# A change to a kernel

A Trainium2 kernel in raw Bass. Each change is traced through the code before it is run; then its result is given, and at the end why.

## The inputs

From the reference program:

~~~python
D_MODEL = 1024
BATCH = 1
SEQ = 512
DEPTH = 2
DEC_BATCH = 8
DEC_SEQ = 8
PAST_LEN = 2048
PAGE_SIZE = 128
N_A_LAYERS = DEPTH // 2
N_B_LAYERS = DEPTH - N_A_LAYERS
D_FF = 2816
EXPAND = 2
D_INNER = EXPAND * D_MODEL
SSM_HEAD_DIM = 64
SSM_HEADS = D_INNER // SSM_HEAD_DIM
SSM_GROUPS = 4
SSM_D_STATE = 128
CONV_WIDTH = 4
CONV_DIM = D_INNER + 2 * SSM_GROUPS * SSM_D_STATE
D_IN_PROJ = D_INNER + CONV_DIM + SSM_HEADS
SSD_CHUNK = 128
WINDOW = 128
ATT_HEAD_DIM = 64
N_Q_HEADS = D_MODEL // ATT_HEAD_DIM
N_KV_HEADS = 4
Q_PER_KV = N_Q_HEADS // N_KV_HEADS
NORM_EPS = 1e-5
kernel_name = 'hybrid_ssd_swa_yoco_step'
_drawn_inputs = setup_inputs
def setup_inputs(seed: int = 0) -> dict:
    key = jax.random.key(seed)
    ks = iter(jax.random.split(key, 32))
    f32 = jnp.float32
    def nrm(shape, scale):
        return jax.random.normal(next(ks), shape, f32) * scale
    def gain(shape):
        return 1.0 + 0.05 * jax.random.normal(next(ks), shape, f32)
    dt0 = jnp.exp(jax.random.uniform(next(ks), (N_A_LAYERS, SSM_HEADS), f32,
                                     math.log(1e-3), math.log(1e-1)))
    return {
        'x_prompt': nrm((BATCH, SEQ, D_MODEL), 1.0),
        'x_sample': nrm((DEC_BATCH, DEC_SEQ, D_MODEL), 1.0),
        'state_ssm': nrm((N_A_LAYERS, DEC_BATCH, SSM_HEADS, SSM_HEAD_DIM, SSM_D_STATE), 0.1),
        'state_conv': nrm((N_A_LAYERS, DEC_BATCH, CONV_WIDTH - 1, CONV_DIM), 1.0),
        'cache_k_win': nrm((DEC_BATCH, WINDOW, N_KV_HEADS, ATT_HEAD_DIM), 1.0),
        'cache_v_win': nrm((DEC_BATCH, WINDOW, N_KV_HEADS, ATT_HEAD_DIM), 1.0),
        'ffn1_norm': gain((DEPTH, D_MODEL)),
        'ffn1_w_gu': nrm((DEPTH, D_MODEL, 2 * D_FF), D_MODEL ** -0.5),
        'ffn1_w_down': nrm((DEPTH, D_FF, D_MODEL), D_FF ** -0.5),
        'mix_norm': gain((DEPTH, D_MODEL)),
        'ffn2_norm': gain((DEPTH, D_MODEL)),
        'ffn2_w_gu': nrm((DEPTH, D_MODEL, 2 * D_FF), D_MODEL ** -0.5),
        'ffn2_w_down': nrm((DEPTH, D_FF, D_MODEL), D_FF ** -0.5),
        'ssm_w_in': nrm((N_A_LAYERS, D_MODEL, D_IN_PROJ), D_MODEL ** -0.5),
        'ssm_conv_w': jax.random.uniform(next(ks), (N_A_LAYERS, CONV_WIDTH, CONV_DIM), f32, -0.5, 0.5),
        'ssm_conv_b': nrm((N_A_LAYERS, CONV_DIM), 0.02),
        'ssm_dt_bias': dt0 + jnp.log(-jnp.expm1(-dt0)),
        'ssm_a_log': jnp.log(jax.random.uniform(next(ks), (N_A_LAYERS, SSM_HEADS), f32, 1.0, 16.0)),
        'ssm_d': gain((N_A_LAYERS, SSM_HEADS)),
        'ssm_gate_norm': gain((N_A_LAYERS, D_INNER)),
        'ssm_w_out': nrm((N_A_LAYERS, D_INNER, D_MODEL), D_INNER ** -0.5),
        'kv_norm': gain((D_MODEL,)),
        'w_kv': nrm((D_MODEL, 2 * N_KV_HEADS * ATT_HEAD_DIM), D_MODEL ** -0.5),
        'attn_w_q': nrm((N_B_LAYERS, D_MODEL, N_Q_HEADS * ATT_HEAD_DIM), D_MODEL ** -0.5),
        'attn_sinks': nrm((N_B_LAYERS, N_Q_HEADS), 0.5),
        'attn_w_o': nrm((N_B_LAYERS, N_Q_HEADS * ATT_HEAD_DIM, D_MODEL), (N_Q_HEADS * ATT_HEAD_DIM) ** -0.5),
        'final_norm': gain((D_MODEL,)),
    }
def setup_inputs(seed=0):
    import zlib
    import numpy as np
    out = dict(_drawn_inputs(seed))
    spreads = {}
    factors = {'ffn2_norm': 2.807, 'attn_sinks': 3.584}
    for name, (base, spread) in spreads.items():
        noise = np.random.default_rng([zlib.crc32(name.encode()), seed]).standard_normal(out[name].shape)
        drawn = base * np.exp(spread * noise) if base else spread * noise
        out[name] = __import__('jax').numpy.asarray(drawn.astype(out[name].dtype))
    for name, factor in factors.items():
        out[name] = (out[name] * factor).astype(out[name].dtype)
    return out
~~~

## The kernel

This version passes the check below. Parts that the changes do not touch are left out, as marked.

~~~python
from contextlib import ExitStack
import numpy as np
import concourse.bass as bass
from concourse import mybir
F32 = mybir.dt.float32
F32R = mybir.dt.float32r
ALU = mybir.AluOpType
ACT = mybir.ActivationFunctionType
P = 128
D_MODEL, D_FF = 1024, 2816
SEQ, DEC_BATCH, DEC_SEQ = 512, 8, 8
S = DEC_BATCH * DEC_SEQ
T = SEQ + S
HALF = T // 2
NK = D_MODEL // P
NF = D_FF // P
# ... lines 17 to 20 left out
L = 128
# ... lines 22 to 49 left out
PLAN = unit_plan()
# ... lines 51 to 60 left out
FFN = ("gu0", "gu1", "gu2", "gu3")
PLAIN = 3
SEVEN = NF - PLAIN
# ... lines 64 to 80 left out
Y_ORDER = EARLY + tuple(t for t in range(NX) if t not in EARLY)
# ... lines 82 to 92 left out
def build(nc, w, x_in, params, consts, att_consts, dt_params, conv_state, ssm_state, ssm_state_t, cache_kt, cache_v,
          cache_kv, y_out, ssm_p_out, ssm_s_out, conv_p_out, conv_s_out, kwin_p_out, vwin_p_out, kv_kept_out,
          kv_new_out, cum_rows):
    with ExitStack() as ctx:
# ... lines 97 to 120 left out
        part = ffn("part", [P, 3, HALF])
        silu = ffn("silu", [P, T])
        up = part[:, 0:2, :]
# ... lines 124 to 200 left out
        psum = ctx.enter_context(nc.psum_tensor("psum", [P, 8, 512], F32))
        acc = psum[:, 0:4, :]
        nrm = psum[:, 4:6, :]
        bank = [psum[:, b, :] for b in range(8)]
        def sem(name):
            return ctx.enter_context(nc.semaphore(name))
# ... lines 207 to 209 left out
        product = sem("product")
        p1_kept = sem("p1_kept")
        part_ready = sem("part_ready")
# ... lines 213 to 232 left out
        h_lo = sem("h_lo")
# ... lines 234 to 243 left out
        conv_saved = sem("conv_saved")
        cleared = sem("cleared")
        dt_act = sem("dt_act")
        dt_dve = sem("dt_dve")
        dt_turned = sem("dt_turned")
        dt_kept = sem("dt_kept")
        b_turned, cb_done = sem("b_turned"), sem("cb_done")
        b_kept = sem("b_kept")
        cb_kept = sem("cb_kept")
        bm_ready = sem("bm_ready")
        z_tanh, z_ready = sem("z_tanh"), sem("z_ready")
        x_turned = sem("x_turned")
        cum_done, cum_kept, rows_stored = sem("cum_done"), sem("cum_kept"), sem("rows_stored")
        a_loaded = sem("a_loaded")
        gap_ready, e_ready, e2_ready = sem("gap_ready"), sem("e_ready"), sem("e2_ready")
        xdt_ready, xdd_ready = sem("xdt_ready"), sem("xdd_ready")
        m_ready = sem("m_ready")
        s_ready, ss_ready = sem("s_ready"), sem("ss_ready")
        h_step = sem("h_step")
        h0_loaded, h0t_loaded = sem("h0_loaded"), sem("h0t_loaded")
        h0_decayed = sem("h0_decayed")
        ss_final = sem("ss_final")
        decay_ready = sem("decay_ready")
        ssd_done = sem("ssd_done")
        skip_ready = sem("skip_ready")
        ys_raw, ys_kept = sem("ys_raw"), sem("ys_kept")
        y_step = sem("y_step")
        ysq, gsum_step = sem("ysq"), sem("gsum_step")
        hp_stored, hs_stored = sem("hp_stored"), sem("hs_stored")
        cnew_stored = sem("cnew_stored")
        gnorm_sum = sem("gnorm_sum")
        gvar, grstd = sem("gvar"), sem("grstd")
        yn_ready, y_hi, y_lo = sem("yn_ready"), sem("y_hi"), sem("y_lo")
        y_stored = sem("y_stored")
        def out_of(pair):
            return acc[:, 2 * pair:2 * pair + 2, 0:HALF]
        def halves(ap):
            return ap.rearrange("p (a n) -> p a n", a=2)
        def tiles_of(t):
            return lambda k: t[:, k, :]
        def hid(i):
            return hidA[:, i, :] if i < PLAIN else hidA[:, i - NF + NA, :] if i >= NF - PLAIN else hidB[:, i - PLAIN, :]
# ... lines 286 to 292 stand in the diff
            s, at = (PLAN[ph] + (p - 3) // 2) % 2, (p - 3) % 2 * NK // 2 * P
            own = slice(at, at + NK // 2 * P)
            return whi[s][:, own], wlo[s][:, own], op_raw[1 + s][:, own]
        def quarters(ph, g):
            gate, up = (wraw[RAW[PLAN[ph] + 2 * g + u]] for u in range(2))
            cut = NK // 2 * P
            return gate[:, 0:cut], gate[:, cut:2 * cut], up[:, 0:cut], up[:, cut:2 * cut]
        def raw_wait(engine, n, step=0):
            engine.wait_ge(raw_loaded[RAW[n]], 16 * LOADS[n] + step)
        kv_turned = sem("kv_turned")
        kv_kept = sem("kv_kept")
        scores_done = sem("scores_done")
        soft = sem("soft")
        p_exp = sem("p_exp")
        den = sem("den")
        p_ready = sem("p_ready")
        p_turned, pt_ready = sem("p_turned"), sem("pt_ready")
        pv_done = sem("pv_done")
        o_hi, o_lo = sem("o_hi"), sem("o_lo")
        qsam_ready = sem("qsam_ready")
        ksam_ready = sem("ksam_ready")
        ssc_done = sem("ssc_done")
        ssoft = sem("ssoft")
        sp_exp, sden, sp_ready = sem("sp_exp"), sem("sden"), sem("sp_ready")
        sn_ready, sp_turned, spt_ready, spn_ready, spv_done = sem("sn_ready"), sem("sp_turned"), sem("spt_ready"), sem("spn_ready"), sem("spv_done")
        kcache_loaded, vsam_loaded = sem("kcache_loaded"), sem("vsam_loaded")
        att_loaded, att_cleared = sem("att_loaded"), sem("att_cleared")
        win_stored, new_stored, cache_moved = sem("win_stored"), sem("new_stored"), sem("cache_moved")
        block = ctx.enter_context(nc.Block())
        def column(at, c, stride=1):
            return prm[:, at + c * stride:at + c * stride + 1] if isinstance(c, int) else prm[:, bass.ds(c * stride + at, 1)]
        def att_col(at, head):
            return attc[:, at + head:at + head + 1] if isinstance(head, int) else attc[:, bass.ds(head + at, 1)]
        def sample_out(kp):
            return bank[1 + 2 * kp][:, 0:256].rearrange("p (b g t) -> p g b t", b=DEC_BATCH, g=QH // KVH)
        def sample_of(t, kp):
            return t[:, kp:NK:2, SEQ:T].rearrange("p g (b t) -> p g b t", b=DEC_BATCH)
        @block.sync
        def _(sp):
            sp.dma_start(wraw[0][:], w[0]).then_inc(raw_loaded[0], 16)
            for k in range(NK):
                sp.dma_start(x[:, k, :], x_in[:, k, :]).then_inc(x_loaded[k], 16)
                if k == 1:
                    sp.dma_start(wraw[1][:], w[1]).then_inc(raw_loaded[1], 16)
            def stream(a, b):
                pairs = (b - a) // 2
                with sp.Fori(0, pairs) as i:
# ... lines 340 to 347 left out
            def gate_up(ph):
                n, before = PLAN[ph], FFN.index(ph) * SEVEN
# ... lines 350 to 360 left out
                with sp.Fori(0, (NF - PLAIN - 2) // 2) as i:
                    for b in range(2):
                        sp.wait_ge(op_lo, 14 * i + 7 * (before + b + 1))
# ... lines 364 to 366 left out
                sp.wait_ge(op_lo, 7 * (before + SEVEN - 2))
                for u in range(2):
                    load(n + 2 * NF - 2 + u)
                sp.wait_ge(op_lo, 7 * (before + SEVEN - 1))
# ... lines 371 to 375 left out
            for half in range(2):
                cols = slice(half * HALF, (half + 1) * HALF)
                for i, (a, b) in enumerate(Y_PARTS):
                    sp.wait_ge(y_ready, len(Y_PARTS) * half + i + 1)
                    sp.dma_start(y_out[:, a:b, cols], ybuf[:, a:b, cols]).then_inc(y_stored, 16)
# ... lines 381 to 387 left out
        def _(pe):
            def unit(n, step, width, pair, hi, lo, k0, start, stop, k_wait=None, norm_after=None, used=None, middle=None):
# ... lines 390 to 392 left out
                for k in range(width):
                    if k_wait is not None:
                        pe.wait_ge(k_wait[0], k_wait[1] + k + 1)
                    products = ((whi, hi), (whi, lo), (wlo, hi))
                    for i, (wt, m) in enumerate(products):
                        for half in range(2):
                            last = pe.matmul(acc[:, 2 * pair + half, 0:HALF], wt[s][:, k * P:(k + 1) * P],
# ... lines 400 to 402 left out
                    if used is not None and k < width - 1:
                        last.then_inc(used, 1)
                    if norm_after is not None and k == (5 if norm_after else 1):
                        norm(norm_after)
                    if middle is not None and k == 1:
# ... lines 408 to 413 left out
            def first_unit():
                for i, (wt, m, w_ready, x_ready) in enumerate(((whi, xhi, weights_hi, xg_hi), (whi, xlo, weights_hi, xg_lo),
                                                               (wlo, xhi, weights_lo, xg_hi))):
                    pe.wait_ge(w_ready, 1)
                    for k in range(NK):
                        pe.wait_ge(x_ready, k + 1)
                        for half in range(2):
                            last = pe.matmul(acc[:, half, 0:HALF], wt[0][:, k * P:(k + 1) * P],
# ... lines 422 to 424 left out
            def half_unit(n, step, pair, part, rhs=(xhi, xlo)):
                s = n % 2
                if part == 0:
                    pe.wait_ge(weights_lo, n + step + 1)
                for k in range(4 * part, 4 * part + 4):
                    for i, (wt, m) in enumerate(((whi, rhs[0]), (whi, rhs[1]), (wlo, rhs[0]))):
                        for half in range(2):
                            last = pe.matmul(acc[:, 2 * pair + half, 0:HALF], wt[s][:, k * P:(k + 1) * P],
                                             m[:, k, half * HALF:(half + 1) * HALF],
                                             start=k == 0 and i == 0, stop=k == NK - 1 and i == 2)
                if part == 1:
                    last.then_inc(units_done, 1)
            def norm(e):
                pe.wait_ge(sumsq, NK * (e + 1))
                if e == 0:
                    pe.wait_ge(c_loaded, 16)
                for half in range(2):
                    last = pe.matmul(nrm[:, half, 0:HALF], cst[:, C_ONES:C_ONES + P], sqsum[:, half * HALF:(half + 1) * HALF],
                                     start=True, stop=True)
                last.then_inc(norm_sum, 1)
            def last_norm(half):
                cols = slice(half * HALF, (half + 1) * HALF)
                pe.wait_ge(sumsq, NK * NORM["final"] + NK - 1)
                pe.matmul(nrm[:, half, 0:HALF], cst[:, C_ONES:C_ONES + P], sqsum[:, cols], start=True, stop=False)
                pe.wait_ge(last_square, half + 1)
                pe.matmul(nrm[:, half, 0:HALF], cst[:, C_ONES:C_ONES + P], sq[:, cols], start=False,
                          stop=True).then_inc(norm_sum, 1)
            def last_tile(n, pair, widths):
                unit(n, 0, widths[0], pair, tiles_of(hhi), hlo, 0, True, False)
                for half in range(2):
                    for a in (1, 2):
                        s = (n + a) % 2
                        if half == 0:
                            pe.wait_ge(weights_lo, n + a + 1)
                        for k in range(widths[a]):
                            for i, (wt, m) in enumerate(((whi, tiles_of(hhi)), (whi, hlo), (wlo, tiles_of(hhi)))):
                                last = pe.matmul(acc[:, 2 * pair + half, 0:HALF], wt[s][:, k * P:(k + 1) * P],
                                                 m(UNIT * a + k)[:, half * HALF:(half + 1) * HALF],
                                                 start=False, stop=a == 2 and k == widths[2] - 1 and i == 2)
                            if half == 1 and a == 1 and k == 4:
                                last_norm(0)
                    last.then_inc(half_done, 1)
                last_norm(1)
            def gate_up(ph, with_norm=True):
                n, m, f = PLAN[ph], TILE[ph], FFN.index(ph)
                before = f * SEVEN
                def times(p):
                    hi, lo, _ = operand(ph, p)
                    for k in range(NK // 2):
                        cols = slice(k * P, (k + 1) * P)
                        for i, (wt, m) in enumerate(((hi, Bhi), (hi, Blo), (lo, Bhi))):
                            last = pe.matmul(of_p[p], wt[:, cols], m[:, p, k, :], start=k == 0 and i == 0,
                                             stop=k == NK // 2 - 1 and i == 2)
                    last.then_inc(product, 1)
                def seven(i, first=False):
                    at = before + i
                    def ready(p, count):
                        if first:
                            pe.wait_ge(b_lo, 7 * f + p + 1)
                        pe.wait_ge(op_lo, 7 * i + (7 * before + count))
                    ready(0, 1)
                    if not first or before:
                        pe.wait_ge(p1_kept, i + before)
                    times(0)
                    ready(1, 2)
                    if not first or before:
# ... lines 491 to 498 stand in the diff
                        pe.wait_ge(h_ready, NF * f + PLAIN)
                    times(3)
# ... lines 501 to 509 stand in the diff
                        pe.wait_ge(evicted, m + 2 * g + u + 1)
                        if n + 2 * g + u == 0:
                            first_unit()
                            continue
                        unit(n + 2 * g + u, 0, NK, (m + u) % 2, tiles_of(xhi), tiles_of(xlo), 0, True, True,
                             (xg_lo, NK * XG[ph]) if g == 0 and u == 0 else None,
                             norm_after=NORM[ph] if g == 0 and with_norm and u == (ph == "gu0") else None)
                seven(0, True)
                with pe.Fori(1, SEVEN) as i:
                    seven(i)
                pe.sem_inc(units_done, 2 * SEVEN)
            def residual(ph, widths, hi, lo, ready, before, kwise=False, done=0, last=False):
                n, m, per = PLAN[ph], TILE[ph], len(widths)
                def body(i, first=False):
                    for d in range(2):
                        pe.wait_ge(evicted, m + 2 * i + d + 1)
                        for a, width in enumerate(widths):
                            by_tile = first and d == 0
                            if not (kwise or by_tile):
                                pe.wait_ge(ready, before + UNIT * a + width)
                            unit(n + per * d + a, 2 * per * i, width, (m + d) % 2, hi, lo, UNIT * a, a == 0,
                                 a == per - 1, (ready, before + UNIT * a) if by_tile else None)
                if not kwise and not done:
                    body(0, True)
                with pe.Fori(1, NK // 2 - 1 if last else NK // 2) as i:
                    body(i)
                if last:
                    at = 2 * per * (NK // 2 - 1)
                    pe.wait_ge(evicted, m + NK - 1)
                    for a, width in enumerate(widths):
                        unit(n + at + a, 0, width, m % 2, hi, lo, UNIT * a, a == 0, a == per - 1)
                    pe.wait_ge(evicted, m + NK)
                    last_tile(n + at + per, (m + 1) % 2, widths)
            def key_value():
                n, m = PLAN["kv"], TILE["kv"]
                for c in range(4):
                    pe.wait_ge(evicted, m + c + 1)
                    unit(n + c, 0, NK, (m + c) % 2, tiles_of(xhi), tiles_of(xlo), 0, True, True,
                         (xg_lo, NK * XG["kv"]) if c == 0 else None, norm_after=NORM["kv"] if c == 0 else None,
                         used=xg_used if c == 3 else None)
            def b_and_c():
                pe.wait_ge(evicted, TILE["dt"] + 1)
                unit(PLAN["dt"], 0, NK, 0, tiles_of(xhi), tiles_of(xlo), 0, True, True, (xg_lo, NK * XG["dt"]), norm_after=NORM["dt"])
                for c in range(2 * GROUPS):
                    pe.wait_ge(evicted, TILE["bc"] + c + 1)
                    half_unit(PLAN["bc"] + c, 0, (c + 1) % 2, 0)
                    if c == 6:
                        turn_dt()
                    if c == 7:
                        b_c_product(0)
                    half_unit(PLAN["bc"] + c, 0, (c + 1) % 2, 1)
            def b_c_product(g):
                pe.wait_ge(conv_done, 2 * (GROUPS + g) + 2)
                if g == 1:
                    pe.wait_ge(cum_kept, 5)
                if g:
# ... lines 566 to 570 left out
                for c in range(NC):
                    cols = slice(c * L, (c + 1) * L)
                    pe.matmul(bank[7][:, cols], BT[:, g, cols], CT[:, g, cols], start=True, stop=True)
# ... lines 574 to 619 left out
            def outputs(p, g):
# ... lines 621 to 635 left out
                for c in range(NC):
                    cols = slice(c * L, (c + 1) * L)
                    for h, rows in enumerate(both):
                        pe.matmul(bank[7][rows, cols], xdt[:, c, rows], E[p % 2][:, h, cols], start=True, stop=True)
# ... lines 640 to 643 left out
            def heads():
                n, m = PLAN["xz"], TILE["xz"]
                def body(p, g, first=False, more=True, stats=None):
# ... lines 647 to 664 left out
                    if stats is not None:
# ... lines 666 to 679 left out
            def out_products(d, first, end):
                n = PLAN["out"] + 2 * (first // NK) + d
                pe.wait_ge(weights_lo, n + 1)
                for i in range(first, end):
                    pe.wait_ge(y_lo, i + 1)
                    t, cols = Y_ORDER[i], slice(i % NK * P, (i % NK + 1) * P)
                    for a, (wt, y) in enumerate(((whi, yhi), (whi, ylo), (wlo, yhi))):
                        for half in range(2):
                            last = pe.matmul(acc[:, 2 * d + half, 0:HALF], wt[n % 2][:, cols],
# ... lines 689 to 711 left out
            def turn_keys_values():
                pe.wait_ge(evicted, TILE["q"] + 2)
                for c in range(2):
                    for b in range(NC):
                        pe.transpose(psum[:, 2 + b // 2, (b % 2) * 256 + c * P:(b % 2) * 256 + (c + 1) * P],
# ... lines 717 to 721 left out
            def scores(j, kp):
                pe.wait_ge(evicted, TILE["q"] + j + 3)
                for c in range(NC):
# ... lines 725 to 727 left out
                    for h in range(2):
                        rows = slice(HD * h, HD * (h + 1))
                        last = pe.matmul(psum[:, 2 + 2 * h + lo_col // 512, lo_col % 512:lo_col % 512 + (keys.stop - keys.start)],
# ... lines 731 to 733 left out
            def turn_probs(j, h, b):
# ... lines 735 to 739 left out
                for t in range(2 * NC - 1):
                    last = pe.transpose(psum[:, b + t // 4, (t % 4) * P:(t % 4 + 1) * P],
# ... lines 742 to 752 left out
            def attention():
# ... lines 754 to 769 left out
                with pe.Fori(1, QH // KVH) as g:
                    body(g, 0)
                    body(g, 1)
            def sample_scores():
# ... lines 774 to 777 left out
                for b in range(DEC_BATCH):
                    for kv in range(KVH):
                        last = pe.matmul(psum[32 * kv:32 * kv + 32, (1, 3, 7)[b // 3], (b % 3) * KS:(b % 3 + 1) * KS],
# ... lines 781 to 783 left out
            def o_products(d, half, ks, first=False, end=False):
                n = PLAN["o"] + d
                pe.wait_ge(weights_lo, n + 1)
                for k in ks:
                    pe.wait_ge(o_lo, k + 1 if half == 0 else NK + k % 2 + 1)
                    for i, (wt, src) in enumerate(((whi, ohi), (whi, olo), (wlo, ohi))):
                        last = pe.matmul(acc[:, 2 * d + half, 0:HALF], wt[n % 2][:, k * P:(k + 1) * P],
# ... lines 791 to 793 left out
            def turn_samples():
                for part in range(2):
                    pe.wait_ge(sp_ready, part + 1)
                    for b in range(4 * part, 4 * part + 4):
                        last = pe.transpose(bank[4 + part][:, (b % 4) * P:(b % 4 + 1) * P], psam[:, b, 0:WINDOW], ident)
# ... lines 799 to 855 left out
        def _(act):
# ... lines 857 to 864 left out
                act.activation(xhi[:, k, :], x[:, k, :], ACT.Copy, scale=prm[:, gain + k:gain + k + 1] if isinstance(k, int)
                               else prm[:, bass.ds(k + gain, 1)]).then_inc(xg_hi, 1)
            def rms(e):
                act.wait_ge(norm_sum, e + 1)
                if e:
                    act.wait_ge(evicted, LAST_SCALED[e])
                act.activation(halves(rstd[:]), nrm[:, :, 0:HALF], ACT.Ln, scale=1.0 / D_MODEL, bias=eps[:]).then_inc(log_ready, 1)
                act.wait_ge(log_ready, e + 1)
                act.activation(rstd[:], rstd[:], ACT.Exp, scale=-0.5).then_inc(rstd_ready, 1)
            def gate_up(ph, with_norm=True):
                n, m, f = PLAN[ph], TILE[ph], FFN.index(ph)
                before = f * SEVEN
                def b_high(p):
                    act.wait_ge(b_raw, 12 * f + (4, 9, 11, 8, 10, 8, 12)[p])
                    act.activation(Bhi[:, p, :, :], Braw[:, p, :, :], ACT.Copy).then_inc(b_hi, 1)
                def raw_high(p, quarter):
                    act.activation(operand(ph, p)[0], quarter, ACT.Copy).then_inc(op_hi, 1)
                def sum_high(p, i, which):
                    act.wait_ge(op_sum, 4 * i + (4 * before + which))
                    hi, _, raw = operand(ph, p)
                    act.activation(hi, raw, ACT.Copy).then_inc(op_hi, 1)
                def plain_silu(g):
                    act.wait_ge(evicted, m + 2 * g + 3)
                    act.activation(silu[:], silu[:], ACT.Silu).then_inc(silu_ready, 1)
                def hidden_hi(i):
                    act.activation(hhi[:, i, :], hid(i), ACT.Copy).then_inc(h_hi, 1)
                def seven(i, g, step, last=False):
                    a11, a12, a21, a22 = quarters(ph, g + 1) if not last else [None] * 4
                    act.wait_ge(product, 7 * i + (7 * before + 1))
                    act.wait_ge(h_ready, i + (NF * f + PLAIN))
                    act.activation(part[:, 0, :], of_p[0], ACT.Copy).then_inc(p1_kept, 1)
                    if last:
                        hidden_hi(0)
                        hidden_hi(1)
                        act.wait_ge(product, 7 * i + (7 * before + 2))
                        hidden_hi(2)
                        hidden_hi(3)
                        act.wait_ge(product, 7 * i + (7 * before + 3))
                        hidden_hi(4)
                        hidden_hi(5)
                    else:
                        raw_wait(act, n + 2 * g + 2, step)
# ... lines 907 to 912 stand in the diff
                        hidden_hi(6)
                        hidden_hi(7)
                        act.wait_ge(product, 7 * i + (7 * before + 5))
# ... lines 916 to 922 stand in the diff
                    if last:
                        for k in range(9, 12):
                            hidden_hi(k)
                        act.wait_ge(product, 7 * i + (7 * before + 7))
                        first_down(1)
                        for k in range(12, NF):
                            if k == NF - 1:
                                act.wait_ge(h_ready, NF * (f + 1))
                            hidden_hi(k)
                    else:
                        sum_high(5, i + 1, 4)
                        act.wait_ge(product, 7 * i + (7 * before + 7))
                        raw_wait(act, n + 2 * g + 3, step)
                        raw_high(6, a22)
                def first_down(u):
                    k = n + 2 * NF + u
                    raw_wait(act, k)
                    act.activation(whi[k % 2][:], wraw[RAW[k]][:], ACT.Copy).then_inc(weights_hi, 1)
                if with_norm and ph != "gu0":
                    rms(NORM[ph])
                split_hi(n + 2, 0)
                if ph == "gu0":
                    rms(NORM[ph])
                plain_silu(0)
                split_hi(n + 3, 0)
                b_high(B11)
                split_hi(n + 4, 0)
                plain_silu(1)
                b_high(T1)
                b_high(T2)
                split_hi(n + 5, 0)
                b_high(B21)
                b_high(T3)
                b_high(B22)
                if not with_norm:
                    b_high(T4)
                plain_silu(2)
                a11, a12, a21, a22 = quarters(ph, PLAIN)
                raw_wait(act, n + 2 * PLAIN)
                raw_high(0, a11)
                act.wait_ge(units_done, n + 2 * PLAIN - 1)
                raw_high(3, a12)
# ... lines 965 to 972 left out
                raw_high(6, a22)
                act.sem_inc(weights_hi, 2 * SEVEN)
                with act.Fori(0, (SEVEN - 3) // 2) as j:
                    for b in range(2):
                        seven(2 * j + b, PLAIN + b, 16 * j)
                for i in range(SEVEN - 3, SEVEN):
                    seven(i, PLAIN + i, 0, last=i == SEVEN - 1)
            def last_gained(k, cols=slice(0, T)):
                act.activation(ybuf[:, k, cols], x[:, k, cols], ACT.Copy,
                               scale=prm[:, G_FINAL + k:G_FINAL + k + 1] if isinstance(k, int)
                               else prm[:, bass.ds(k + G_FINAL, 1)]).then_inc(y_gained, 1)
            def residual(ph, per, gain, last=False, kwise=False):
                n, m = PLAN[ph], TILE[ph]
                def body(i, splits=2 * per, skip=0):
                    for d in range(2):
# ... lines 988 to 990 left out
                        if gain is not None:
# ... lines 992 to 998 left out
                with act.Fori(1 if kwise else 0, NK // 2 - 1) as i:
# ... lines 1000 to 1025 left out
            def softplus(part):
                s1, e, u, ln, r = dts
                if part == 0:
# ... lines 1029 to 1083 left out
            def heads():
                n = PLAN["xz"]
                def body(p, first=False, more=True, stats=None):
# ... lines 1087 to 1093 left out
                    if more:
# ... lines 1095 to 1098 left out
                        if stats is not None:
# ... lines 1100 to 1139 left out
            def group_log(g, b):
                act.wait_ge(gnorm_sum, g + 1)
                act.activation(gsum[:, g, :], psum[:, b:b + 2, :].rearrange("p b n -> p (b n)")[:, 0:T], ACT.Ln,
# ... lines 1143 to 1170 left out
            def attention():
                n, m = PLAN["q"], TILE["q"]
                def copy_probs(j, heads=2):
                    for h in range(heads):
                        act.wait_ge(p_turned, 2 * j + h + 1)
                        act.wait_ge(pv_done, j)
                        act.activation(PT[:, h, :, :].rearrange("p t q -> p (t q)"),
                                       psum[:, 6:8, :].rearrange("p b n -> p (b n)")[:, 0:(2 * NC - 1) * P],
# ... lines 1179 to 1192 left out
                def body(g, kp, first=False):
                    j = 2 * g + kp
                    if first:
                        act.wait_ge(kv_turned, 1)
                        act.activation(VT[:].rearrange("p b v -> p (b v)").rearrange("p (a n) -> p a n", a=2), psum[:, 2:4, :],
# ... lines 1198 to 1215 left out
                with act.Fori(1, QH // KVH) as g:
# ... lines 1217 to 1227 left out
            def sample_attention():
                for part in range(2):
                    act.wait_ge(sp_turned, part + 1)
                    act.activation(PTs[:, 4 * part:4 * part + 4, :].rearrange("p b r -> p (b r)"), bank[4 + part],
# ... lines 1232 to 1262 left out
            for half in range(2):
                cols = slice(half * HALF, (half + 1) * HALF)
                act.wait_ge(x_last, half + 1)
                act.activation(sq[:, cols], x[:, NK - 1, cols], ACT.Square).then_inc(last_square, 1)
                last_gained(NK - 1, cols)
                act.wait_ge(norm_sum, NORM["final"] + half + 1)
                act.activation(rstd[:, cols], nrm[:, half, 0:HALF], ACT.Ln, scale=1.0 / D_MODEL,
                               bias=eps[:]).then_inc(log_ready, 1)
                act.wait_ge(log_ready, NORM["final"] + half + 1)
                act.activation(rstd[:, cols], rstd[:, cols], ACT.Exp, scale=-0.5).then_inc(rstd_ready, 1)
        @block.vector
        def _(dve):
# ... lines 1275 to 1290 left out
            def gate_up(ph, gain, with_norm=True):
                n, m, f = PLAN[ph], TILE[ph], FFN.index(ph)
                before = f * SEVEN
# ... lines 1294 to 1305 left out
                def low(p, i, count, quarter=None):
                    dve.wait_ge(op_hi, 7 * i + (7 * before + count))
# ... lines 1308 to 1310 left out
                    dve.tensor_tensor(lo, raw if quarter is None else quarter, hi.bitcast(F32),
                                      ALU.subtract).then_inc(op_lo, 1)
                def total_wait(i, count):
                    dve.wait_ge(op_sum, 4 * i + (4 * before + count))
# ... lines 1315 to 1329 left out
                def gather(i, out, p, other, count=None):
                    if count is not None:
                        dve.wait_ge(part_ready, 7 * i + (7 * before + count))
                    dve.tensor_tensor(out, of_p[p], other, ALU.add).then_inc(part_ready, 1)
                def done(i, p):
                    dve.wait_ge(product, 7 * i + (7 * before + p))
                def seven(i, g, step, out, last=False):
                    a11, a12, a21, a22 = quarters(ph, g + 1) if not last else [None] * 4
                    done(i, 2)
                    if last:
                        hidden_lo(0)
                    else:
                        raw_wait(dve, n + 2 * g + 2, step)
                        raw_wait(dve, n + 2 * g + 3, step)
                        op_total(1, a21, a22, ALU.add)
                    done(i, 3)
                    dve.wait_ge(p1_kept, i + (before + 1))
                    gather(i, part[:, 1, :], 2, part[:, 0, :])
                    gather(i, part[:, 2, :], 1, part[:, 1, :], 1)
                    if last:
                        hidden_lo(1)
                    else:
                        low(0, i + 1, 1, a11)
                        total_wait(i + 1, 1)
                        op_total(2, raw_of(1), a11, ALU.subtract)
                    done(i, 4)
                    gather(i, silu[:, 0:HALF], 3, part[:, 0, :])
                    if last:
                        hidden_lo(2)
                    else:
                        low(1, i + 1, 2)
                        low(3, i + 1, 4, a12)
                    done(i, 5)
                    gather(i, part[:, 0, :], 4, part[:, 1, :], 3)
                    gather(i, part[:, 1, :], 1, part[:, 0, :], 4)
                    if last:
                        split_lo(n + 2 * NF, 0)
                        hidden_lo(3)
                    else:
                        op_total(4, a11, a21, ALU.subtract)
                    done(i, 6)
                    gather(i, silu[:, HALF:T], 5, part[:, 2, :], 2)
                    if last:
                        hidden_lo(4)
                        hidden_lo(5)
                    else:
                        total_wait(i + 1, 2)
                        op_total(5, a12, raw_of(2), ALU.subtract)
                        low(2, i + 1, 3)
                        low(4, i + 1, 5)
                    done(i, 7)
                    gather(i, part[:, 0, :], 6, part[:, 0, :], 5)
                    dve.wait_ge(gate_half, 2 * i + (2 * before + 2))
                    dve.wait_ge(part_ready, 7 * i + (7 * before + 7))
                    dve.tensor_tensor(halves(out), halves(silu[:]), up, ALU.mult).then_inc(h_ready, 1)
                    if last:
                        for k in range(6, NF):
                            if k == 9:
                                split_lo(n + 2 * NF + 1, 0)
                            if k == 17:
                                split_lo(n + 2 * NF + 2, 0)
                            hidden_lo(k)
                    else:
                        low(5, i + 1, 6)
                        low(6, i + 1, 7, a22)
                if ph == "gu0":
                    split_lo(n + 2, 0)
                if with_norm:
                    rms(NORM[ph])
                plain_gate(0)
                if ph != "gu0":
                    split_lo(n + 2, 0)
                if with_norm:
                    for k in range(6):
                        normed(k, gain)
                plain_up(0)
                split_lo(n + 3, 0)
                plain_hidden(0)
                if with_norm:
                    normed(6, gain)
                    normed(7, gain)
                b_sum(T1, T4, B11, 8)
                b_sum(T3, B22, T4, 8)
                plain_gate(1)
                split_lo(n + 4, 0)
                b_sum(T2, B22, T1, 9)
                b_sum(T4, B21, T2, 11)
                b_low(B11)
                plain_up(1)
                split_lo(n + 5, 0)
                plain_hidden(1)
                b_low(T1)
                b_low(T2)
                b_low(B21)
                plain_gate(2)
                b_low(T3)
                b_low(B22)
                if not with_norm:
                    b_low(T4)
                a11, a12, a21, a22 = quarters(ph, PLAIN)
# ... lines 1430 to 1436 left out
                low(3, 0, 2, a12)
# ... lines 1438 to 1440 left out
                op_total(5, a12, raw_of(2), ALU.subtract)
# ... lines 1442 to 1449 left out
                dve.sem_inc(evicted, 2 * SEVEN)
                dve.sem_inc(weights_lo, 2 * SEVEN)
                with dve.Fori(0, (SEVEN - 3) // 2) as j:
                    for b in range(2):
                        seven(2 * j + b, PLAIN + b, 16 * j, hidB[:, 2 * j + b, :])
                for i in range(SEVEN - 3, SEVEN):
                    seven(i, PLAIN + i, 0, hid(PLAIN + i), last=i == SEVEN - 1)
            def residual(ph, per, gain, q, scale=None, last=False, kwise=False):
                n, m = PLAN[ph], TILE[ph]
                def body(i, first=False, splits=2 * per, skip=0):
                    for d in range(2):
                        for a in range(per - 1):
                            if skip <= per * d + a < splits:
                                split_lo(n + 2 + per * d + a, 2 * per * i)
                            if a == 0 and not (first and d == 0) and gain is not None:
# ... lines 1465 to 1468 left out
                        if scale is None:
# ... lines 1470 to 1475 left out
                        if per == 1 and not (first and d == 0) and gain is not None:
                            gained_lo(2 * i + d - 1, gain, q)
                body(0, True, skip=2 if kwise else 1 if per == 3 else 0)
                with dve.Fori(1, NK // 2 - 1) as i:
# ... lines 1480 to 1484 left out
                if gain is not None:
                    gained_lo(NK - 1, gain, q)
            def last_tiles(n, per, scale):
# ... lines 1488 to 1494 left out
                for half in range(2):
                    cols = slice(half * HALF, (half + 1) * HALF)
                    dve.wait_ge(half_done, half + 1)
                    dve.scalar_tensor_tensor(x[:, NK - 1, cols], acc[:, 2 + half, 0:HALF], scale, x[:, NK - 1, cols], ALU.mult,
# ... lines 1499 to 1503 left out
            def scale_out(part, half):
                a, b = Y_PARTS[part]
                cols = slice(half * HALF, (half + 1) * HALF)
                dve.wait_ge(y_gained, b if b < NK else NK + half)
                dve.wait_ge(rstd_ready, NORM["final"] + half + 1)
                dve.tensor_tensor(ybuf[:, a:b, cols], ybuf[:, a:b, cols], rstd[:, cols].unsqueeze(1).to_broadcast([P, b - a, HALF]),
# ... lines 1510 to 1567 left out
            def evict_dt():
                dve.wait_ge(units_done, PLAN["dt"] + 1)
                dve.tensor_tensor(halves(dts[0][:]), psum[0:HEADS, 0:2, 0:HALF],
                                  halves(rstd[0:HEADS, :]), ALU.mult).then_inc(evicted, 1)
            def softplus(part):
                s1, e, u, ln, r = dts
                if part == 0:
# ... lines 1575 to 1600 left out
            def heads():
# ... lines 1602 to 1664 left out
                def body(p, g, first=False, more=True):
# ... lines 1666 to 1678 left out
                    dve.tensor_tensor(h0s[:].rearrange("p b n -> p (b n)").rearrange("p (a n) -> p a n", a=2), psum[:, 3:5, :],
# ... lines 1680 to 1751 left out
            def attention():
                n, m = PLAN["q"], TILE["q"]
                def softmax_in(g, kp):
                    for h in range(2):
# ... lines 1756 to 1758 left out
                        flat = psum[:, 2 + 2 * h:4 + 2 * h, :].rearrange("p b n -> p (b n)")
# ... lines 1760 to 1803 left out
                with dve.Fori(1, QH // KVH - 1) as g:
# ... lines 1805 to 1811 left out
                dve.tensor_copy(PT[:, 1, :, :].rearrange("p t q -> p (t q)"),
                                psum[:, 4:6, :].rearrange("p b n -> p (b n)")[:, 0:(2 * NC - 1) * P]).then_inc(pt_ready, 1)
# ... lines 1814 to 1828 left out
            def sample_weights():
                for part in range(2):
                    own = slice(4 * part, 4 * part + 4)
                    dve.wait_ge(sp_exp, 4 * part + 5)
                    dve.tensor_tensor(srsum[:, own], srsum[:, own], sesink[:, own], ALU.add).then_inc(sden, 1)
                    dve.wait_ge(sden, 2 * part + 1)
                    dve.reciprocal(srden[:, own], srsum[:, own]).then_inc(sden, 1)
                    dve.wait_ge(sden, 2 * part + 2)
                    dve.tensor_tensor(psn[:, 32 * part:32 * part + 32].rearrange("p (b t) -> p b t", b=4), psam[:, own, WINDOW:KS],
# ... lines 1838 to 1878 left out
        def _(pool):
            def squares(e, first_tile, tiles=NK):
# ... lines 1881 to 1890 left out
                with pool.Fori(1, tiles) as k:
# ... lines 1892 to 1916 left out
            def heads():
                m = TILE["xz"]
                def body(p, g, first=False, more=True, finish=()):
                    pool.wait_ge(e2_ready, 2 * p + 2)
                    pool.wait_ge(h0_loaded, 16 * p + 16)
                    for part in range(2):
                        pool.wait_ge(weights_lo, PLAN["xz"] + 2 * p + 4 + (part if more else 0))
                        own = slice(4 * part, 4 * part + 4)
                        last = SEQ + DEC_SEQ * (4 * part + 1) - 1
# ... lines 1926 to 1990 left out
            def attention():
# ... lines 1992 to 2006 left out
                with pool.Fori(0, NK) as j:
# ... lines 2008 to 2047 left out
    I = {k: np.asarray(v) for k, v in inputs.items()}
# ... lines 2049 to 2125 left out
~~~

## The check

Each version is built for the chip and then run in the instruction-level simulator with its race detector on. The run must end, and the outputs must be finite and agree with the reference within bounds. A version can fail by a data race, a semaphore race, a deadlock, NaN or inf, wrong values, a read of memory that it has not written, or a refusal by the build. The simulator fills memory that was never written with NaN and refuses most reads of bytes that still belong to an earlier tile.

## Change 1, to the kernel above

~~~diff
--- before.py
+++ after.py
@@ -286,7 +286,7 @@
         def hlo(i):
             return hloA[:, i, :] if i < PLAIN else hloA[:, i - NF + NA, :] if i >= NF - PLAIN else hloB[:, i - PLAIN, :]
         B11, T1, T2, B21, T3, B22, T4 = range(7)
-        of_p = [psum[:, b, 0:HALF] for b in (4, 5, 6, 7, 2, 3, 6)]
+        of_p = [psum[:, b, 0:HALF] for b in (4, 5, 6, 7, 2, 3, 0)]
         def operand(ph, p):
             if p < 3:
                 return ophi_own[:, p, :], oplo_own[:, p, :], op_raw[0][:, p, :]
@@ -491,8 +491,6 @@
                         pe.wait_ge(part_ready, 7 * i + (7 * before - 2))
                     times(1)
                     ready(2, 4)
-                    if not first or before:
-                        pe.wait_ge(part_ready, 7 * i + 7 * before)
                     times(2)
                     ready(3, 4)
                     if first:
@@ -501,9 +499,12 @@
                     ready(4, 5)
                     times(4)
                     ready(5, 6)
+                    if not first or before:
+                        pe.wait_ge(part_ready, 7 * i + (7 * before - 1))
                     times(5)
                     ready(6, 7)
-                    pe.wait_ge(part_ready, 7 * i + (7 * before + 1))
+                    if not first or before:
+                        pe.wait_ge(part_ready, 7 * i + 7 * before)
                     times(6)
                 for g in range(PLAIN):
                     for u in range(2):
@@ -907,6 +908,8 @@
                         raw_high(0, a11)
                         sum_high(1, i + 1, 1)
                         sum_high(2, i + 1, 2)
+                        act.wait_ge(product, 7 * i + (7 * before + 4))
+                        raw_high(3, a12)
                     act.wait_ge(part_ready, 7 * i + (7 * before + 3))
                     act.activation(silu[:, 0:HALF], silu[:, 0:HALF], ACT.Silu).then_inc(gate_half, 1)
                     if last:
@@ -916,7 +919,6 @@
                         first_down(0)
                         hidden_hi(8)
                     else:
-                        raw_high(3, a12)
                         sum_high(4, i + 1, 3)
                     act.wait_ge(part_ready, 7 * i + (7 * before + 6))
                     act.activation(silu[:, HALF:T], silu[:, HALF:T], ACT.Silu).then_inc(gate_half, 1)
~~~

### Trace

1. Hunks in order.
- `of_p`: product 6 (T4) moves from bank 6 to bank 0, columns 0:HALF.
- PE `seven`: the `part_ready` wait `7*i + 7*before` before `times(2)` goes.
- PE: a new wait `7*i + (7*before - 1)` stands before `times(5)`. Before `times(6)`, the wait `+1` becomes `7*i + 7*before`, skipped when first and `before` is 0.
- ACT: `raw_high(3, a12)` moves ahead of the first-half Silu, behind a new `product` wait of `+4`.
- ACT: the old `raw_high(3, a12)` is removed.

2. Constants: NF = 22, SEVEN = 19, HALF = 288. Products 0..6 use banks 4,5,6,7,2,3,0. The `gather` calls in one trip read, in order: p2 (count 1), p1 (2), p3 (3), p4 (4), p1 again (5), p5 (6), p6 (7). ACT reads p0 and increments `p1_kept`.

3. Is bank 6 safe without the removed wait? Take trip i=5, before=0. `times(1)` is behind `part_ready >= 33`, so five gathers of trip 4 have completed. The only reader of bank 6 is now gather 1. PE takes its stream in order, so `times(2)`, `times(3)` and `times(4)` (banks 6, 7, 2; gathers 1, 3, 4) are all covered by 33.

4. `times(5)` writes bank 3, whose last reader is gather 6 of trip 4, count 34. The new wait is 7*5-1 = 34. `times(6)` writes bank 0, read by gather 7, count 35; the wait is 35. Trip 1 gives 6 and 7, trip 18 gives 125 and 126. Each steady-state reuse is ordered.

5. First trip, bank 0: the six plain tiles used pairs 0 and 1. The wait `h_ready >= NF*f + PLAIN` stands before `times(3)` and means all three plain hidden tiles exist, hence their accumulators were read. Bank 0 is free by `times(6)`, even with the new wait skipped.

6. ACT move: which buffer does `raw_high(3)` overwrite? Operand 3 lives in `whi[s]`, last read by `times(3)`, product 4 of trip i. The added wait `7*i + (7*before + 4)` closes that. The increment order on `op_hi` stays 0,1,2,3,4, so `low(3, i + 1, 4, a12)` still counts right. `a12` is covered by `raw_wait(act, n + 2 * g + 2, step)`. No cycle: product 4 needs only operands already made, prior-trip gathers and the prior trip's `p1_kept`, and in the first trip the plain hidden tiles.

7. Who writes bank 0 after the last trip? The following down projection, through `unit`, writes `acc[:, 2 * pair + half, 0:HALF]` with pair `(m + d) % 2`. `first_unit` puts tile 0 in banks 0 and 1, and each gate/up phase has 2*22 = 44 tiles, so the first down tile after gu0 has m = 44, pair 0: banks 0 and 1.

8. Does `pe.wait_ge(evicted, m + 2 * i + d + 1)` hold it until gather 7? `plain_silu` waits `m + 2*g + 3` for tile 2g, so the count carries an offset of 2. DVE does `dve.sem_inc(evicted, 2 * SEVEN)`, 38, before its product loop. With six plain evictions the count reaches 2+6+38 = 46 there, and the down tile asks 45. It passes at once, with no link to gather 7.

9. The other waits. `hidden_lo(0)` runs in the last trip right after `done(i, 2)`, and with `by_tile` tile k=0 asks only `before + 1` on `h_lo`. The weights: `split_lo(n + 2 * NF, 0)` is issued after gather 5, before `done(i, 6)`. `first_down(0)` on ACT also precedes the second Silu. None follows gather 7. Lines 390-392 of `unit` and the residual call sites are left out; no printed wait there names `part_ready`.

10. So after `times(6)` of i=18, PE goes on to a `start` matmul into bank 0 for down tile 0, k=0. Gather 7, `part[:, 0, :] = of_p[6] + part[:, 0, :]`, starts only when product 7 is complete, so it reads bank 0 just then. Same bank, same quadrants, TensorE write against VectorE read: the Trainium skill (PSUM) calls this a `PSUM_COLLISION`, and the data could be overwritten too.

11. Were banks 2 and 3 exposed the same way? Down tile 1 (pair 1) comes after tile 0, whose last k needs `h_lo` of hidden tile 21. `hidden_lo(21)` is issued after gather 7 and the final multiply, so those banks are protected. Bank 0 lies in the pair used first and lacks that chain.

12. Weighing: steady-state reuse and the ACT move hold. The hand-over to the down projection leaves gather 7's read of bank 0 unordered with tile 0's first matmul, and both become ready at nearly the same moment. The forecast is a reported data race on PSUM bank 0 at the end of gu0, ahead of any comparison of values. The remaining doubt is an unseen wait in the omitted lines.

Verdict before the run: it fails with a data race (chance of passing: 7 in 100).

### Result

The version failed with a data race.

~~~text
PsumBankConflict: PSUM bank conflict (core 0): PE WRITE(psum) and the earlier DVE READ(psum) both use PSUM bank 0, partitions 0-31, and nothing orders them: the earlier instruction is DVE instruction #417 and engine PE is only synchronized with DVE instructions through #412.
Prior Instruction I-13067 : DVE TensorTensor wait:S[part_ready]>=131 out=[dt.float32@part_71_set:[[864, 128], [1, 288]]] in=[dt.float32@psum_set:[[4096, 128], [1, 288]], dt.float32@part_71_set:[[864, 128], [1, 288]]] op=AluOpType.add  update:S[part_ready]++1
Current Instruction I-1132 :  PE Matmult wait:S[h_lo]>=1 out=[dt.float32@psum_set:[[4096, 128], [1, 288]]] in=[dt.float32r@hhi_80_set:[[12672, 128], [1, 288]], dt.float32r@whi0_54_set:[[1024, 128], [1, 128]]] start_tensor_calc=True stop_tensor_calc=False tile_size=(128, 128) tile_position=(0, 0) 
~~~

## Trying a fix

Step 10 found this fault. DVE's gather 7 of trip 18 waits `part_ready` >= 7*18 + 5 = 131 and reads bank 0; PE's first down matmul itself carries only the wait `h_lo` >= 1. `gate_up` must end on PE with `part_ready` at 7*19 = 133, for every phase.

~~~diff
--- before.py
+++ after.py
@@ -520,4 +520,5 @@
                     seven(i)
                 pe.sem_inc(units_done, 2 * SEVEN)
+                pe.wait_ge(part_ready, 7 * (before + SEVEN))
             def residual(ph, widths, hi, lo, ready, before, kwise=False, done=0, last=False):
                 n, m, per = PLAN[ph], TILE[ph], len(widths)
~~~

The count 7 * (before + SEVEN) is reached only by gather 7 of the phase's last trip, so PE writes bank 0 for the down projection after that read. Gather 7 needs product 7 and splits whose printed waits do not name a down matmul, so no cycle appears, and `units_done` is raised before the wait. All four phases share the line. What remains is a second fault in left-out lines that this one hid. Chance of passing: 88 in 100.

The patched version passed the check.

The 133 named before the patch is the count for `gu0` alone; with `before` at 19, 38 and 57 the same line asks 266, 399 and 532. The run confirms that, with the new wait, the moved product and the moved `raw_high(3, a12)` pass in the simulator; the patched version was not run on a chip. The patch cures the fault and keeps the whole change. It gives up the overlap of the first down matmul with gather 7. Sending the last trip's product 7 to bank 6, behind gather 1, is another place. No run tested one hunk alone.

## Why change 1 failed

The deciding rule is the PSUM page of the Trainium skill: a TensorE write and a VectorE read in the same bank and quadrant must be ordered. A chip would be harmed: the overlap raises `PSUM_COLLISION` and spoils reads, and the matmul may also overwrite the product. Before the change no such order was needed here, since product 7 sat in bank 6, outside `acc`, which the down tiles write.

The trace in hindsight. The forecast was right, and by the real cause. Steps 8 to 10 decided it, and they hold. Step 7's m = 44 leans on the left-out `TILE` table, and step 9 on the unseen lines of `unit`; the message settles both for this tile, since it shows bank 0 written with PE synchronized only through DVE instruction #412. The patched version keeps the moved `raw_high(3, a12)` and the steady-state waits, which supports steps 3, 4 and 6 in the simulator.

To carry over. When a product inside a loop moves to a PSUM bank that the next phase's accumulator also uses, follow the last trip's reader against that phase's first write. Check that the waits there really come after the reader, since an eviction count raised in advance does not cover a read that is issued after the increment.
